# A change to a kernel

A Trainium2 kernel in raw Bass for eight cores. Each change is traced through the code before it is run; then its result is given, and at the end why.

## The inputs

From the reference program:

~~~python
D_MODEL = 1024
BATCH = 1
SEQ = 1024
DEPTH = 1
N_MIXERS = 2
N_CONV_LAYERS = (DEPTH + N_MIXERS - 1) // N_MIXERS
N_ATTN_LAYERS = DEPTH // N_MIXERS
CONV_KERNEL = 31
CONV_EXPAND = 2
HEAD_DIM = 128
HEADS_PER_GROUP = D_MODEL // HEAD_DIM
DILATED_GROUPS = ((128, 1), (512, 4), (2048, 16))
N_GROUPS = len(DILATED_GROUPS)
N_TOTAL_HEADS = N_GROUPS * HEADS_PER_GROUP
GROUP_WIDTH = HEADS_PER_GROUP * HEAD_DIM
QKV_WIDTH = N_GROUPS * 3 * GROUP_WIDTH
BLOCK = 128
ALIBI_MAX = 8.0
D_FF = 2816
FFN_KERNEL = 3
EPS = 1e-6
kernel_name = "hybrid_conformer_dilated_attn_convffn"
_drawn_inputs = setup_inputs
def setup_inputs(seed: int = 0) -> dict:
    key = jax.random.key(seed)
    ks = jax.random.split(key, 24)
    f32 = jnp.float32
    nrm = lambda k, shape, scale: jax.random.normal(k, shape, f32) * scale
    D, Lc, La = D_MODEL, N_CONV_LAYERS, N_ATTN_LAYERS
    return {
        "x": jax.random.normal(ks[0], (BATCH, SEQ, D), f32),
        "norm_mix": 1.0 + nrm(ks[1], (DEPTH, D), 0.02),
        "norm_ffn": 1.0 + nrm(ks[2], (DEPTH, D), 0.02),
        "cm_w_in": nrm(ks[3], (Lc, D, CONV_EXPAND * D), D ** -0.5),
        "cm_b_in": nrm(ks[4], (Lc, CONV_EXPAND * D), 0.02),
        "cm_dw": nrm(ks[5], (Lc, CONV_KERNEL, D), CONV_KERNEL ** -0.5),
        "cm_dw_b": nrm(ks[6], (Lc, D), 0.02),
        "cm_ln_g": 1.0 + nrm(ks[7], (Lc, D), 0.02),
        "cm_ln_b": nrm(ks[8], (Lc, D), 0.02),
        "cm_w_out": nrm(ks[9], (Lc, D, D), D ** -0.5),
        "cm_b_out": nrm(ks[10], (Lc, D), 0.02),
        "at_w_qkv": nrm(ks[11], (La, D, QKV_WIDTH), D ** -0.5),
        "at_q_norm": 1.0 + nrm(ks[12], (La, N_TOTAL_HEADS, HEAD_DIM), 0.02),
        "at_k_norm": 1.0 + nrm(ks[13], (La, N_TOTAL_HEADS, HEAD_DIM), 0.02),
        "at_w_out": nrm(ks[14], (La, GROUP_WIDTH, D), GROUP_WIDTH ** -0.5),
        "ff_w_up": nrm(ks[15], (DEPTH, D, 2 * D_FF), D ** -0.5),
        "ff_dw": nrm(ks[16], (DEPTH, FFN_KERNEL, 2 * D_FF), FFN_KERNEL ** -0.5),
        "ff_dw_b": nrm(ks[17], (DEPTH, 2 * D_FF), 0.02),
        "ff_w_down": nrm(ks[18], (DEPTH, D_FF, D), D_FF ** -0.5),
    }
def setup_inputs(seed=0):
    import zlib
    import numpy as np
    out = dict(_drawn_inputs(seed))
    spreads = {}
    factors = {'norm_mix': 4.163,
     'norm_ffn': 4.129,
     'cm_b_in': 4.276,
     'cm_ln_g': 4.179,
     'cm_ln_b': 5.058,
     'cm_b_out': 3.004,
     'ff_dw_b': 4.381,
     'cm_dw_b': 5.21}
    for name, (base, spread) in spreads.items():
        noise = np.random.default_rng([zlib.crc32(name.encode()), seed]).standard_normal(out[name].shape)
        drawn = base * np.exp(spread * noise) if base else spread * noise
        out[name] = __import__('jax').numpy.asarray(drawn.astype(out[name].dtype))
    for name, factor in factors.items():
        out[name] = (out[name] * factor).astype(out[name].dtype)
    return out
~~~

## The kernel

This version passes the check below. Parts that the changes do not touch are left out, as marked.

~~~python
from contextlib import ExitStack
import concourse.bass as bass
from concourse import mybir
F32 = mybir.dt.float32
F32R = mybir.dt.float32r
ALU = mybir.AluOpType
ACT = mybir.ActivationFunctionType
P = 128
EPS = 1e-6
CORES = 8
PE_TILE, PE_TAPS = 6, 23
def column_layout(KT, TAPS, NP, FFK):
    at, n = {}, 0
    for name, size in (("norm_mix", KT), ("norm_ffn", KT), ("b_in", 2 * KT), ("dw_b", KT), ("ln_g", KT), ("ln_b", KT),
                       ("b_out", KT), ("halo_mask", FFK - 1), ("dw", KT * TAPS), ("ff_dw", 2 * NP * FFK),
                       ("ff_dw_b", 2 * NP)):
        at[name] = n
        n += size
    return at, n
def conformer_ffn_core(nc, x, early_in, cols_in, diag_in, gate_in, value_in, w_in, w_out, w_up, w_down, out, TAPS, FFK):
    T, D = out.shape
    KT = D // P
    NP = w_up.shape[0]
    W = x.shape[2] * 2 // KT
    TC = T + FFK - 1
    PAD = TAPS - 1
    HALO = W - T
    assert HALO == PAD + FFK - 1 and T == P and KT == 8 and w_in.shape[0] == KT - 1
    at, NCOLS = column_layout(KT, TAPS, NP, FFK)
    EARLY = at["dw"]
    FIRST_TAPS = (18, 19, 18, 19, 18, 19, PE_TAPS, 20)
    DVE_TILES = tuple(c for c in range(KT) if c != PE_TILE)
    POOL_SUMS = [0]
    for taps in FIRST_TAPS:
        POOL_SUMS.append(POOL_SUMS[-1] + TAPS - taps - 1)
    PRODUCTS_BEFORE = (0, 6, 19, 31, 44, 56, 69, 77)
    SQUARES_AFTER = (83, 89)
    GLU_AT = {0: {16: 1}, 1: {15: 2}, 2: {13: 3}, 3: {11: 4}, 4: {8: 5}, 5: {6: 6}}
    JOIN_AT, JOIN_POOL_AT = 1, 5
    RING = 6
    RMS1_AFTER = 3
    LOAD_COLS, LOADS, KEEP_WARM, KEEP_WARM_CONV = 512, 9, 13, 9
    PACED_IN, PACE = 3, 4
    POOL_SCALED = (slice(4, 6), slice(6, 8))
    RESIDUALS_FIRST = 4
    SQUARES_FOLDED = {3: (1, 2, 3), 4: (4,), 5: (5,), 6: (6,)}
    SHIFT_TILES, SHIFT_AFTER = (0, 1, 2), 5
    SHIFT_PRODUCT = 66
    SHIFTED_LATE, SHIFT_AT = 5, (5, 11)
    STATS = (0, 1, 2, 3, 4, 5, 6, 7)
    BIG, SMALL = 8, 8
    CH = 1
    LAG = 2
    WD = LAG + 1
    NCH = KT // CH
    SUMMED = 2
    UNFOLDED = (4, 6)
    HALVES = (slice(0, KT // 2), slice(KT // 2, KT))
    B_GATE, B_A, B_STAT, B_PECONV = 0, 2, 7, 0
    B_IDLE = 5
    B_CONV = (4, 5)
    B_MEAN, B_VAR, B_RMS2 = 6, 7, 4
    B_OUT = (0, 1, 2, 3, 4, 5, 4, 5)
    B_DOWN = 6
    UP_BANKS = 6
    ctx = ExitStack()
    with ctx:
        def sb(name, shape, dt=F32):
            return ctx.enter_context(nc.sbuf_tensor(name, shape, dt))
        def sem(name):
            return ctx.enter_context(nc.semaphore(name))
        xT = sb("xT", [P, KT, W])
        sq = sb("sq", [P, KT, W])
        xg = sb("xg", [P, KT, W])
        first_tile = sb("first_tile", [P, 2, W])
        hT = sb("hT", [P, KT, W])
        uT = sb("uT", [P, KT, W])
        vT = sb("vT", [P, KT, TC])
        zT = sb("zT", [P, KT, TC])
        x2T = sb("x2T", [P, KT, TC])
        std = sb("std", [P, W])
        rstd = sb("rstd", [P, W])
        sig = sb("sig", [P, 2, W])
        prods = sb("prods", [P, RING, TC])
        pool_acc = sb("pool_acc", [P, 2, TC])
        pool_sum = sb("pool_sum", [P, 2, TC])
        pe_part = sb("pe_part", [P, TC])
        neg_shift = sb("neg_shift", [P, TC])
        off_sq = sb("off_sq", [P, TC])
        var = sb("var", [P, TC])
        cols = sb("cols", [P, NCOLS])
        ones = sb("ones", [P, P])
        ident = sb("ident", [P, P])
        counts = sb("counts", [P, LOAD_COLS], mybir.dt.int32)
        spread = sb("spread", [P, LOAD_COLS], F32R)
        zeros = sb("zeros", [P, W])
        eps = sb("eps", [P, 1])
        unread = sb("unread", [P, 1])
        diag = sb("diag", [P, PE_TAPS, P])
        big = sb("big", [P, BIG, 2, KT, P])
        small = sb("small", [P, SMALL, D])
        wd_hi = sb("wd_hi", [P, WD, D], F32R)
        wd_lo = sb("wd_lo", [P, WD, D], F32R)
        y_g = sb("y_g", [P, 2, T])
        y_v = sb("y_v", [P, 2, T])
# ... lines 106 to 110 left out
        ps = ctx.enter_context(nc.psum_tensor("ps", [P, 8, 512], F32))
        def col(name, n=0):
            o = at[name] + n
            return cols[:, o:o + 1]
        def tap_col(c, j):
            return col("dw", c * TAPS + j)
        x_loaded = [sem(f"x_loaded{n}") for n in range(2)]
        cols_loaded, taps_loaded, stored = sem("cols_loaded"), sem("taps_loaded"), sem("stored")
        gate0_loaded = [sem(f"gate0_loaded{n}") for n in range(2)]
        big_loaded = [sem(f"big_loaded{n}") for n in range(BIG)]
        small_loaded = [sem(f"small_loaded{n}") for n in range(SMALL)]
        zeros_ready = sem("zeros_ready")
        ones_ready, ident_zero, ident_ready = sem("ones_ready"), sem("ident_zero"), sem("ident_ready")
        diag_loaded = sem("diag_loaded")
        counts_ready, spread_ready = sem("counts_ready"), sem("spread_ready")
        x_squared = sem("x_squared")
        x_folded, rms1_summed, std1_ready, rstd1_ready, h1_ready, h1_pool_ready = (
            sem("x_folded"), sem("rms1_summed"), sem("std1_ready"), sem("rstd1_ready"), sem("h1_ready"),
            sem("h1_pool_ready"))
        xg_ready, first_scaled = sem("xg_ready"), sem("first_scaled")
        gate_done, a_done, sig_raw, sig_ready, glu_ready = (
            sem("gate_done"), sem("a_done"), sem("sig_raw"), sem("sig_ready"), sem("glu_ready"))
        dve_tap = [sem("dve_tap_even"), sem("dve_tap_odd")]
        dve_conv, dve_joined, product_ready, pool_tap, pe_conv, pe_conv_out = (
            sem("dve_conv"), sem("dve_joined"), sem("product_ready"), sem("pool_tap"), sem("pe_conv"),
            sem("pe_conv_out"))
        shift_summed, shift_ready, shifted, part_shifted, v_squared, off_ready, squares_ready = (
            sem("shift_summed"), sem("shift_ready"), sem("shifted"), sem("part_shifted"), sem("v_squared"),
            sem("off_ready"), sem("squares_ready"))
        off_squared, centred, var_ready, std_ready, rstd_ready, scaled, z_ready = (
            sem("off_squared"), sem("centred"), sem("var_ready"), sem("std_ready"),
            sem("rstd_ready"), sem("scaled"), sem("z_ready"))
        out_done, x2_ready, x2_squared, x2_folded, rms2_summed, std2_ready, rstd2_raw, rstd2_ready, h2_ready = (
            sem("out_done"), sem("x2_ready"), sem("x2_squared"), sem("x2_folded"), sem("rms2_summed"),
            sem("std2_ready"), sem("rstd2_raw"), sem("rstd2_ready"), sem("h2_ready"))
# ... lines 146 to 150 left out
            sem("silu_ready"), sem("act_ready"), sem("act_hi_ready"), sem("act_lo_ready"), sem("wd_hi_ready"),
            sem("wd_lo_ready"), sem("down_done"))
        summed = [sem(f"summed{n}") for n in range(2)]
        out_ready = [sem(f"out_ready{n}") for n in range(2)]
        def conv_slot(n, e):
            return ps[:, B_CONV[n % 2], e * 256:e * 256 + TC]
        shifted_ready, squared = {PE_TILE: (pe_conv_out, 1)}, {}
        for n, c in enumerate(DVE_TILES):
            shifted_ready[c] = (shifted, 1) if c < SHIFTED_LATE else (dve_conv, n + 1)
        for c in range(KT):
            squared[c] = max(c - SHIFTED_LATE + 2, 1)
        def up_tile(p, half):
            return first_tile[:, half, 0:TC] if p == 0 else ps[:, (2 * p + half) % UP_BANKS, 0:TC]
        block = ctx.enter_context(nc.Block())
        @block.sync
        def _(sp):
            def load_big(n, src):
                sp.dma_start(big[:, n % BIG].rearrange("p g k c -> p (g k c)"), src).then_inc(big_loaded[n % BIG], 16)
            def load_small(n, src):
                sp.dma_start(small[:, n % SMALL], src).then_inc(small_loaded[n % SMALL], 16)
            for n, k in enumerate(HALVES):
                sp.dma_start(xT[:, k, :].rearrange("p k w -> p (k w)"), x[n]).then_inc(x_loaded[n], 16)
            sp.dma_start(big[:, 0, 0, HALVES[1]].rearrange("p k c -> p (k c)"), gate_in[1]).then_inc(gate0_loaded[1], 16)
            sp.dma_start(big[:, 0, 1].rearrange("p k c -> p (k c)"), value_in).then_inc(big_loaded[0], 16)
            sp.dma_start(cols[:, EARLY:], cols_in).then_inc(taps_loaded, 16)
            for c in range(1, KT):
                load_big(c, w_in[c - 1])
            sp.dma_start(diag[:, :, :].rearrange("p j c -> p (j c)"), diag_in).then_inc(diag_loaded, 16)
            for m in range(KT):
                load_small(m, w_out[m])
            for p in range(BIG):
                sp.wait_ge(a_done, p + 1)
                load_big(KT + p, w_up[p])
            for p in range(SMALL):
                sp.wait_ge(out_done, p + 1)
                load_small(KT + p, w_down[p])
            for p in range(NP - SMALL):
                if p + BIG < NP:
                    sp.wait_ge(up_v, p + 1)
                    load_big(KT + BIG + p, w_up[p + BIG])
                sp.wait_ge(wd_lo_ready, p + 1)
                load_small(KT + SMALL + p, w_down[p + SMALL])
            sp.wait_ge(out_ready[0], 1)
            sp.dma_start(out[:, 0:D // 2], out_sb[:, 0:D // 2]).then_inc(stored, 16)
            sp.wait_ge(stored, 2 * 16)
        @block.gpsimd
        def _(pool):
            g = nc.gpsimd
            g.iota(counts[:, :], pattern=[[7919, LOAD_COLS]], base=-4194304, channel_multiplier=40503).then_inc(counts_ready, 1)
            g.memset(ones[:, :], 1.0 / D).then_inc(ones_ready, 1)
            g.memset(eps[:, :], EPS).then_inc(ones_ready, 1)
            g.memset(ident[:, :], 0.0).then_inc(ident_zero, 1)
            g.memset(zeros[:, :], 0.0).then_inc(zeros_ready, 1)
            pool.wait_ge(ident_zero, 1)
            g.affine_select(out=ident[:, :], in_=ident[:, :], compare_op=ALU.not_equal, fill=1.0, base=0,
                            pattern=[[-1, P]], channel_multiplier=1).then_inc(ident_ready, 1)
            pool.wait_ge(xg_ready, KT)
            pool.wait_ge(rstd1_ready, 1)
            for tiles in POOL_SCALED:
                g.tensor_tensor(hT[:, tiles, :], xg[:, tiles, :], rstd[:, :].unsqueeze(1).broadcast_to([P, 2, W]),
                                ALU.mult).then_inc(h1_pool_ready, 1)
            number = 0
            for c in range(KT):
                count = TAPS - FIRST_TAPS[c]
                for i in range(2, count + 1):
                    pool.wait_ge(product_ready, number + min(i + 1, count))
                    summed_so_far = POOL_SUMS[c] + (i - 2 if i == count else max(i - 3, 0))
                    if summed_so_far:
                        pool.wait_ge(pool_tap, summed_so_far)
                    acc = pool_acc[:, i % 2, :]
                    if i < count:
                        before = prods[:, (number + i - 2) % RING, :] if i < 4 else acc
                        ins = g.tensor_tensor(acc, before, prods[:, (number + i) % RING, :], ALU.add)
                    else:
                        n = DVE_TILES.index(c) if c != PE_TILE else 0
                        if n >= 2:
                            pool.wait_ge(dve_conv, n - 1)
                        dst = pe_part[:, :] if c == PE_TILE else pool_sum[:, n % 2, :]
                        ins = g.tensor_tensor(dst, pool_acc[:, 0, :], pool_acc[:, 1, :], ALU.add)
                    ins.then_inc(pool_tap, 1)
                number += count
                if c == PE_TILE:
                    pool.wait_ge(shift_ready, 1)
                    pool.wait_ge(pool_tap, POOL_SUMS[c + 1])
                    g.tensor_tensor(pe_part[:, :], pe_part[:, :], neg_shift[:, :], ALU.add).then_inc(part_shifted, 1)
            pool.wait_ge(h2_ready, KT)
            for p in range(NP):
                pool.wait_ge(wd_hi_ready, p + 1)
                g.tensor_tensor(wd_lo[:, p % WD, :], small[:, p % SMALL, :], wd_hi[:, p % WD, :].bitcast(F32),
                                ALU.subtract).then_inc(wd_lo_ready, 1)
        @block.scalar
        def _(a):
# ... lines 243 to 246 left out
            def load_table(func):
                s.activation(unread[:, :], eps[:, :], func)
# ... lines 249 to 251 left out
            for k in range(KT):
                if k == KT // 2:
                    a.wait_ge(x_loaded[1], 16)
                s.activation(xg[:, k, :], xT[:, k, :], ACT.Copy, scale=col("norm_mix", k)).then_inc(xg_ready, 1)
            a.wait_ge(rms1_summed, 1)
            s.activation(std[:, :], ps[:, B_STAT, 0:W], ACT.Sqrt, bias=eps[:, :]).then_inc(std1_ready, 1)
            load_table(ACT.Sigmoid)
            def sigmoid(c):
# ... lines 260 to 270 left out
                s.activation(sig[:, c % 2, 0:HALO], sig[:, c % 2, 0:HALO], ACT.Copy,
                             scale=col("halo_mask")).then_inc(sig_ready, 1)
            products = [(c, i) for c in range(KT) for i in range(TAPS - FIRST_TAPS[c])]
            def product(number):
                c, i = products[number]
                j = FIRST_TAPS[c] + i
                if i == 0:
                    a.wait_ge(glu_ready, c + 1)
                if number >= RING:
                    m, k = products[number - RING]
                    a.wait_ge(pool_tap, POOL_SUMS[m] + (k - 1 if k >= 2 else k + 1))
                s.activation(prods[:, number % RING, :], uT[:, c, j:j + TC], ACT.Copy,
                             scale=tap_col(c, j)).then_inc(product_ready, 1)
            def shift():
                a.wait_ge(shift_summed, 1)
                s.activation(neg_shift[:, :], ps[:, B_MEAN, 0:TC], ACT.Copy,
                             scale=-KT / len(SHIFT_TILES)).then_inc(shift_ready, 1)
            def square(first, end):
                a.wait_ge(*shifted_ready[end - 1])
                s.activation(sq[:, first:end, 0:TC], vT[:, first:end, :], ACT.Square).then_inc(v_squared, 1)
            a.wait_ge(taps_loaded, 16)
            ends = PRODUCTS_BEFORE[1:] + (len(products),)
            for c in range(KT):
                sigmoid(c)
                for number in range(PRODUCTS_BEFORE[c], ends[c]):
                    product(number)
                    if number == SHIFT_PRODUCT:
                        shift()
                    if number == SQUARES_AFTER[0]:
                        square(0, SHIFTED_LATE)
                    if number == SQUARES_AFTER[1]:
                        square(SHIFTED_LATE, SHIFTED_LATE + 1)
            load_table(ACT.Sqrt)
            for c in range(SHIFTED_LATE + 1, KT):
                if c == PE_TILE:
                    a.wait_ge(pe_conv, 1)
                    s.activation(vT[:, c, :], ps[:, B_PECONV, 0:TC], ACT.Identity, bias=col("dw_b", c)).then_inc(pe_conv_out, 1)
                square(c, c + 1)
            a.wait_ge(off_ready, 1)
            s.activation(off_sq[:, :], ps[:, B_MEAN, 0:TC], ACT.Square).then_inc(off_squared, 1)
            a.wait_ge(var_ready, 1)
            s.activation(std[:, 0:TC], var[:, :], ACT.Sqrt, bias=eps[:, :]).then_inc(std_ready, 1)
            for k in range(KT):
                a.wait_ge(scaled, k // CH + 1)
                s.activation(zT[:, k, :], vT[:, k, :], ACT.Silu, scale=col("ln_g", k),
                             bias=col("ln_b", k)).then_inc(z_ready, 1)
            load_table(ACT.Sqrt)
            for m in range(KT):
                a.wait_ge(x2_ready, m + 1)
                s.activation(sq[:, m, 0:TC], x2T[:, m, :], ACT.Square).then_inc(x2_squared, 1)
                s.activation(xg[:, m, 0:TC], x2T[:, m, :], ACT.Copy, scale=col("norm_ffn", m)).then_inc(x2g_ready, 1)
            a.wait_ge(rms2_summed, 1)
            s.activation(std[:, 0:TC], ps[:, B_RMS2, 0:TC], ACT.Sqrt, bias=eps[:, :]).then_inc(std2_ready, 1)
            def split_down(p):
                a.wait_ge(small_loaded[p % SMALL], 16 * (p // SMALL + 2))
                if p >= WD:
                    a.wait_ge(down_done, p - WD + 1)
                s.activation(wd_hi[:, p % WD, :], small[:, p % SMALL, :], ACT.Copy).then_inc(wd_hi_ready, 1)
            for p in range(NP):
                split_down(p)
                for half, y, done, first in ((0, y_g, up_g, g_first), (1, y_v, up_v, v_first)):
                    f = p + half * NP
                    if p == 0:
                        a.wait_ge(first_up_ready, half + 1)
                    else:
                        a.wait_ge(done, p + 1)
                    if p >= 2:
                        a.wait_ge(act_ready, p - 1)
                    s.activation(y[:, p % 2, :], up_tile(p, half)[:, FFK - 1:], ACT.Identity,
                                 scale=col("ff_dw", (FFK - 1) * 2 * NP + f), bias=col("ff_dw_b", f)).then_inc(first, 1)
                a.wait_ge(g_taps, p + 1)
                s.activation(silu_g[:, p % 2, :], y_g[:, p % 2, :], ACT.Silu).then_inc(silu_ready, 1)
                a.wait_ge(act_ready, p + 1)
                if p > LAG:
                    a.wait_ge(down_done, p - LAG)
                s.activation(act_hi[:, p % (LAG + 1), :], act[:, p % 2, :], ACT.Copy).then_inc(act_hi_ready, 1)
            a.wait_ge(summed[1], 1)
            s.activation(out_sb[:, D // 2:], ps[:, B_DOWN + 1, :], ACT.Copy).then_inc(out_ready[1], 1)
            a.wait_ge(out_ready[1], 1)
            a.dma_start(out[:, D // 2:], out_sb[:, D // 2:]).then_inc(stored, 16)
        @block.vector
        def _(dve):
            v = nc.vector
            dve.wait_ge(counts_ready, 1)
            v.tensor_scalar(spread[:, :], counts[:, :], 0.6180339, None, ALU.mult).then_inc(spread_ready, 1)
            def square(tiles):
                v.tensor_tensor(sq[:, tiles, :], xT[:, tiles, :], xT[:, tiles, :], ALU.mult).then_inc(x_squared, 1)
            dve.wait_ge(x_loaded[0], 16)
            square(HALVES[0])
            dve.wait_ge(x_squared, 1)
            v.tensor_tensor(sq[:, 0:SUMMED, :], sq[:, 0:SUMMED, :], sq[:, SUMMED:2 * SUMMED, :],
                            ALU.add).then_inc(x_folded, 1)
            dve.wait_ge(x_loaded[1], 16)
            for k in UNFOLDED:
                square(slice(k, k + 2))
            def scale_first(half, bank, done):
                dve.wait_ge(done, 1)
                v.tensor_tensor(first_tile[:, half, :], ps[:, bank, 0:W], rstd[:, :],
                                ALU.mult).then_inc(first_scaled, 1)
            def scale_x(tiles):
                v.tensor_tensor(hT[:, tiles, :], xg[:, tiles, :], rstd[:, :].unsqueeze(1).broadcast_to([P, KT // 2, W]),
                                ALU.mult).then_inc(h1_ready, 1)
            def glu(c):
                dve.wait_ge(sig_ready, c + 1)
                if c == 0:
                    dve.wait_ge(first_scaled, 2)
                    value = first_tile[:, 1, :]
                else:
                    dve.wait_ge(a_done, c + 1)
                    value = ps[:, B_A + c % 2, 0:W]
                v.scalar_tensor_tensor(out=uT[:, c, :], in0=value, scalar=col("b_in", c),
                                       in1=sig[:, c % 2, :], op0=ALU.add, op1=ALU.mult).then_inc(glu_ready, 1)
            next_glu = [0]
            def glu_up_to(c):
                while next_glu[0] <= c:
                    glu(next_glu[0])
                    next_glu[0] += 1
# ... lines 388 to 396 left out
            def join(n, ends):
                c = DVE_TILES[n]
                for e in range(2):
                    dve.wait_ge(dve_tap[e], ends[e])
                other = conv_slot(n, FIRST_TAPS[c] % 2)
                v.tensor_tensor(vT[:, c, :], vT[:, c, :], other, ALU.add).then_inc(dve_joined, 1)
            def join_pool(n):
                c = DVE_TILES[n]
                dve.wait_ge(dve_joined, n + 1)
                dve.wait_ge(pool_tap, POOL_SUMS[c + 1])
                v.tensor_tensor(vT[:, c, :], vT[:, c, :], pool_sum[:, n % 2, :], ALU.add).then_inc(dve_conv, 1)
# ... lines 408 to 422 left out
                        ins = v.tensor_scalar(acc, src, w, col("dw_b", c), ALU.mult, ALU.add)
# ... lines 424 to 449 left out
            def over_tiles(ap, width=TC):
                return ap.unsqueeze(1).broadcast_to([P, CH, width])
# ... lines 452 to 508 left out
        def _(pe):
            mm = nc.tensor.matmul
            def keep_busy(times):
                for n in range(times):
                    mm(ps[:, B_IDLE, 0:LOAD_COLS], spread[:, 0:P], spread[:, :], start=True, stop=True)
            def rest(bank, width):
                mm(ps[:, bank, 0:width], zeros[:, 0:P], zeros[:, 0:width], start=False, stop=False)
            pe.wait_ge(spread_ready, 1)
            keep_busy(LOADS)
            pe.wait_ge(zeros_ready, 1)
# ... lines 519 to 522 left out
            def rms1():
                for n, first in enumerate(UNFOLDED):
                    pe.wait_ge(x_squared, n + 2)
                    for k in (first, first + 1):
                        ins = mm(ps[:, B_STAT, 0:W], ones[:, :], sq[:, k, :], start=False, stop=(k == KT - 1))
                ins.then_inc(rms1_summed, 1)
            for c in range(KT):
                for half, bank, signal in ((0, B_GATE, gate_done), (1, B_A, a_done)):
                    if c or half:
                        pe.wait_ge(big_loaded[c], 16)
                    if c >= 2:
                        pe.wait_ge(glu_ready, c - 1)
                    for k in range(KT):
                        if c == half == 0:
                            pe.wait_ge(gate0_loaded[k * 2 // KT], 16)
# ... lines 538 to 546 left out
                        if c == half == 0 and k == RMS1_AFTER:
                            rms1()
                    ins.then_inc(signal, 1)
                if c == SHIFT_AFTER:
                    pe.wait_ge(dve_conv, len(SHIFT_TILES))
                    for k in SHIFT_TILES:
                        ins = mm(ps[:, B_MEAN, 0:TC], ones[:, :], vT[:, k, :], start=(k == SHIFT_TILES[0]),
                                 stop=(k == SHIFT_TILES[-1]))
                    ins.then_inc(shift_summed, 1)
            def stats():
                for c in STATS:
                    start, stop = c == STATS[0], c == STATS[-1]
                    if c == PE_TILE:
                        keep_busy(KEEP_WARM_CONV)
                    if c not in SHIFT_TILES:
                        pe.wait_ge(*shifted_ready[c])
                        off = mm(ps[:, B_MEAN, 0:TC], ones[:, :], vT[:, c, :], start=(c == off_tiles[0]), stop=stop)
                    pe.wait_ge(v_squared, squared[c])
                    squares = mm(ps[:, B_VAR, 0:TC], ones[:, :], sq[:, c, 0:TC], start=start, stop=stop)
                    if stop:
                        off.then_inc(off_ready, 1)
                        squares.then_inc(squares_ready, 1)
            off_tiles = [c for c in STATS if c not in SHIFT_TILES]
            pe.wait_ge(diag_loaded, 16)
            pe.wait_ge(glu_ready, PE_TILE + 1)
            for j in range(PE_TAPS):
                mm(ps[:, B_PECONV, 0:TC], diag[:, j, :], uT[:, PE_TILE, j:j + TC], start=(j == 0), stop=False)
            pe.wait_ge(ident_ready, 1)
            pe.wait_ge(part_shifted, 1)
            mm(ps[:, B_PECONV, 0:TC], ident[:, :], pe_part[:, :], start=False, stop=True).then_inc(pe_conv, 1)
            pe.wait_ge(shift_ready, 1)
            stats()
            keep_busy(KEEP_WARM)
            def out_tile(m, k):
                ins = mm(ps[:, B_OUT[m], 0:TC], small[:, m, k * P:(k + 1) * P], zT[:, k, :],
                         start=(k == 0), stop=(k == KT - 1))
                if k == KT - 1:
                    ins.then_inc(out_done, 1)
            for m in range(KT):
                pe.wait_ge(small_loaded[m], 16)
# ... lines 587 to 595 left out
            def residual(tiles):
                for k in tiles:
                    pe.wait_ge(x2_ready, k + 1)
                    n = k * P % 512
                    mm(ps[:, B_DOWN + k * P // 512, n:n + P], x2T[:, k, FFK - 1:], ident[:, :], start=(n == 0), stop=False,
                       is_transpose=True, skip_group_check=True)
# ... lines 602 to 642 left out
def kernel(x, norm_mix, norm_ffn, cm_w_in, cm_b_in, cm_dw, cm_dw_b, cm_ln_g, cm_ln_b, cm_w_out, cm_b_out,
# ... lines 644 to 648 left out
    taps, ffk, ff = cm_dw.shape[1], ff_dw.shape[1], ff_w_down.shape[1]
# ... lines 650 to 652 left out
    def columns(vec):
        return np.asarray(vec).reshape(-1, P).T
    w_in = np.asarray(cm_w_in)[0].reshape(kt, P, 2, kt, P)[:, :, ::-1].transpose(3, 1, 2, 0, 4).reshape(kt, P, -1)
    w_out = np.asarray(cm_w_out)[0].reshape(kt, P, kt, P).transpose(2, 1, 0, 3).reshape(kt, P, -1)
    w_up = np.asarray(ff_w_up)[0].reshape(kt, P, 2, npair, P).transpose(3, 1, 2, 0, 4).reshape(npair, P, -1)
    w_down = np.asarray(ff_w_down)[0].reshape(npair, P, d)
    gate, value = w_in[0][:, :d].reshape(P, 2, d // 2).transpose(1, 0, 2), w_in[0][:, d:]
    dw = np.asarray(cm_dw)[0].reshape(taps, kt, P).transpose(2, 1, 0)
    diag = np.zeros((P, PE_TAPS, P), np.float32)
    diag[np.arange(P), :, np.arange(P)] = dw[:, PE_TILE, :PE_TAPS]
    shared = {k: np.ascontiguousarray(v) for k, v in
              (("diag", diag.reshape(P, -1)), ("gate", gate), ("value", value), ("w_in", w_in[1:]), ("w_out", w_out), ("w_up", w_up), ("w_down", w_down))}
    x_padded = np.concatenate([np.zeros((halo, d), np.float32), np.asarray(x)[0]], axis=0)
    in_maps = []
    for core in range(CORES):
        mask = np.full((P, ffk - 1), 0.0 if core == 0 else 1.0, np.float32)
        table = np.concatenate(
            [columns(norm_mix), columns(norm_ffn), columns(cm_b_in), columns(cm_dw_b), columns(cm_ln_g),
# ... lines 671 to 677 left out
    aps = {k: nc.dram_tensor(f"in_{k}", v.shape, F32, kind="ExternalInput").ap() for k, v in arrays.items()}
    out = nc.dram_tensor("out", (t, d), F32, kind="ExternalOutput").ap()
# ... lines 680 to 684 left out
~~~

## The check

Each version is built for the chip and then run in the instruction-level simulator with its race detector on. The run must end, and the outputs must be finite and agree with the reference within bounds. A version can fail by a data race, a semaphore race, a deadlock, NaN or inf, wrong values, a read of memory that it has not written, or a refusal by the build. The simulator fills memory that was never written with NaN and refuses most reads of bytes that still belong to an earlier tile.

## Change 1, to the kernel above

~~~diff
--- before.py
+++ after.py
@@ -8,7 +8,8 @@
 P = 128
 EPS = 1e-6
 CORES = 8
-PE_TILE, PE_TAPS = 6, 23
+PE_TILES = (6, 7)
+SHIFTS, GROUP = 4, 32
 def column_layout(KT, TAPS, NP, FFK):
     at, n = {}, 0
     for name, size in (("norm_mix", KT), ("norm_ffn", KT), ("b_in", 2 * KT), ("dw_b", KT), ("ln_g", KT), ("ln_b", KT),
@@ -28,25 +29,31 @@
     assert HALO == PAD + FFK - 1 and T == P and KT == 8 and w_in.shape[0] == KT - 1
     at, NCOLS = column_layout(KT, TAPS, NP, FFK)
     EARLY = at["dw"]
-    FIRST_TAPS = (18, 19, 18, 19, 18, 19, PE_TAPS, 20)
-    DVE_TILES = tuple(c for c in range(KT) if c != PE_TILE)
+    ROUNDS = -(-TAPS // SHIFTS)
+    GROUPS = P // GROUP
+    SPAN = TC + SHIFTS * (ROUNDS - 1)
+    assert SPAN + SHIFTS - 1 == W + 1
+    FIRST_TAPS = (18, 18, 18, 18, 18, 18, TAPS, TAPS)
+    DVE_TILES = tuple(c for c in range(KT) if c not in PE_TILES)
     POOL_SUMS = [0]
     for taps in FIRST_TAPS:
-        POOL_SUMS.append(POOL_SUMS[-1] + TAPS - taps - 1)
-    PRODUCTS_BEFORE = (0, 6, 19, 31, 44, 56, 69, 77)
-    SQUARES_AFTER = (83, 89)
-    GLU_AT = {0: {16: 1}, 1: {15: 2}, 2: {13: 3}, 3: {11: 4}, 4: {8: 5}, 5: {6: 6}}
+        POOL_SUMS.append(POOL_SUMS[-1] + max(TAPS - taps - 1, 0))
+    PRODUCTS_BEFORE = (0, 5, 15, 25, 35, 45, 55, 66)
+    SQUARES_AFTER = (62, 74)
+    SQUARED_LATE = (4, 5, 6, 7)
+    COPIES_AFTER = (70, 77)
+    GLU_AT = {0: {16: 1}, 1: {15: 2}, 2: {11: 3}, 3: {7: 4}, 4: {4: 5}, 5: {3: 6, 11: 7}}
     JOIN_AT, JOIN_POOL_AT = 1, 5
     RING = 6
     RMS1_AFTER = 3
-    LOAD_COLS, LOADS, KEEP_WARM, KEEP_WARM_CONV = 512, 9, 13, 9
+    LOAD_COLS, LOADS, KEEP_WARM = 512, 9, 13
     PACED_IN, PACE = 3, 4
     POOL_SCALED = (slice(4, 6), slice(6, 8))
     RESIDUALS_FIRST = 4
     SQUARES_FOLDED = {3: (1, 2, 3), 4: (4,), 5: (5,), 6: (6,)}
-    SHIFT_TILES, SHIFT_AFTER = (0, 1, 2), 5
-    SHIFT_PRODUCT = 66
-    SHIFTED_LATE, SHIFT_AT = 5, (5, 11)
+    SHIFT_TILES, SHIFT_AFTER = (0, 1, 2), 4
+    SHIFT_PRODUCT = 46
+    SHIFTED_LATE, SHIFT_AT = 4, (4, 11)
     STATS = (0, 1, 2, 3, 4, 5, 6, 7)
     BIG, SMALL = 8, 8
     CH = 1
@@ -56,7 +63,8 @@
     SUMMED = 2
     UNFOLDED = (4, 6)
     HALVES = (slice(0, KT // 2), slice(KT // 2, KT))
-    B_GATE, B_A, B_STAT, B_PECONV = 0, 2, 7, 0
+    B_GATE, B_A, B_STAT, B_PECONV = 0, 2, 7, ((6, 256), (0, 0))
+    SPREAD_AT = (160, 320)
     B_IDLE = 5
     B_CONV = (4, 5)
     B_MEAN, B_VAR, B_RMS2 = 6, 7, 4
@@ -74,7 +82,7 @@
         xg = sb("xg", [P, KT, W])
         first_tile = sb("first_tile", [P, 2, W])
         hT = sb("hT", [P, KT, W])
-        uT = sb("uT", [P, KT, W])
+        uT = sb("uT", [P, KT, W + 1])
         vT = sb("vT", [P, KT, TC])
         zT = sb("zT", [P, KT, TC])
         x2T = sb("x2T", [P, KT, TC])
@@ -84,19 +92,19 @@
         prods = sb("prods", [P, RING, TC])
         pool_acc = sb("pool_acc", [P, 2, TC])
         pool_sum = sb("pool_sum", [P, 2, TC])
-        pe_part = sb("pe_part", [P, TC])
+        shifts = sb("shifts", [P, len(PE_TILES), GROUPS, SPAN])
         neg_shift = sb("neg_shift", [P, TC])
         off_sq = sb("off_sq", [P, TC])
         var = sb("var", [P, TC])
         cols = sb("cols", [P, NCOLS])
         ones = sb("ones", [P, P])
         ident = sb("ident", [P, P])
-        counts = sb("counts", [P, LOAD_COLS], mybir.dt.int32)
         spread = sb("spread", [P, LOAD_COLS], F32R)
         zeros = sb("zeros", [P, W])
         eps = sb("eps", [P, 1])
         unread = sb("unread", [P, 1])
-        diag = sb("diag", [P, PE_TAPS, P])
+        diag = sb("diag", [P, len(PE_TILES), ROUNDS * GROUPS * GROUP])
+        counts = diag[:, 0, 0:LOAD_COLS].bitcast(mybir.dt.int32)
         big = sb("big", [P, BIG, 2, KT, P])
         small = sb("small", [P, SMALL, D])
         wd_hi = sb("wd_hi", [P, WD, D], F32R)
@@ -121,7 +129,7 @@
         small_loaded = [sem(f"small_loaded{n}") for n in range(SMALL)]
         zeros_ready = sem("zeros_ready")
         ones_ready, ident_zero, ident_ready = sem("ones_ready"), sem("ident_zero"), sem("ident_ready")
-        diag_loaded = sem("diag_loaded")
+        diag_loaded = [sem(f"diag_loaded{n}") for n in range(len(PE_TILES))]
         counts_ready, spread_ready = sem("counts_ready"), sem("spread_ready")
         x_squared = sem("x_squared")
         x_folded, rms1_summed, std1_ready, rstd1_ready, h1_ready, h1_pool_ready = (
@@ -134,9 +142,9 @@
         dve_conv, dve_joined, product_ready, pool_tap, pe_conv, pe_conv_out = (
             sem("dve_conv"), sem("dve_joined"), sem("product_ready"), sem("pool_tap"), sem("pe_conv"),
             sem("pe_conv_out"))
-        shift_summed, shift_ready, shifted, part_shifted, v_squared, off_ready, squares_ready = (
-            sem("shift_summed"), sem("shift_ready"), sem("shifted"), sem("part_shifted"), sem("v_squared"),
-            sem("off_ready"), sem("squares_ready"))
+        shift_summed, shift_ready, shifted, v_squared, off_ready, squares_ready, edge_ready, spread_out, copied = (
+            sem("shift_summed"), sem("shift_ready"), sem("shifted"), sem("v_squared"),
+            sem("off_ready"), sem("squares_ready"), sem("edge_ready"), sem("spread_out"), sem("copied"))
         off_squared, centred, var_ready, std_ready, rstd_ready, scaled, z_ready = (
             sem("off_squared"), sem("centred"), sem("var_ready"), sem("std_ready"),
             sem("rstd_ready"), sem("scaled"), sem("z_ready"))
@@ -154,11 +162,12 @@
         out_ready = [sem(f"out_ready{n}") for n in range(2)]
         def conv_slot(n, e):
             return ps[:, B_CONV[n % 2], e * 256:e * 256 + TC]
-        shifted_ready, squared = {PE_TILE: (pe_conv_out, 1)}, {}
+        shifted_ready = {c: (pe_conv_out, n + 1) for n, c in enumerate(PE_TILES)}
         for n, c in enumerate(DVE_TILES):
             shifted_ready[c] = (shifted, 1) if c < SHIFTED_LATE else (dve_conv, n + 1)
-        for c in range(KT):
-            squared[c] = max(c - SHIFTED_LATE + 2, 1)
+        squared = {c: 1 for c in range(SHIFTED_LATE)}
+        for n, c in enumerate(SQUARED_LATE):
+            squared[c] = n + 2
         def up_tile(p, half):
             return first_tile[:, half, 0:TC] if p == 0 else ps[:, (2 * p + half) % UP_BANKS, 0:TC]
         block = ctx.enter_context(nc.Block())
@@ -175,7 +184,9 @@
             sp.dma_start(cols[:, EARLY:], cols_in).then_inc(taps_loaded, 16)
             for c in range(1, KT):
                 load_big(c, w_in[c - 1])
-            sp.dma_start(diag[:, :, :].rearrange("p j c -> p (j c)"), diag_in).then_inc(diag_loaded, 16)
+            sp.wait_ge(spread_ready, 1)
+            for n in range(len(PE_TILES)):
+                sp.dma_start(diag[:, n], diag_in[n]).then_inc(diag_loaded[n], 16)
             for m in range(KT):
                 load_small(m, w_out[m])
             for p in range(BIG):
@@ -196,11 +207,13 @@
         @block.gpsimd
         def _(pool):
             g = nc.gpsimd
-            g.iota(counts[:, :], pattern=[[7919, LOAD_COLS]], base=-4194304, channel_multiplier=40503).then_inc(counts_ready, 1)
+            g.iota(counts, pattern=[[7919, LOAD_COLS]], base=-4194304, channel_multiplier=40503).then_inc(counts_ready, 1)
             g.memset(ones[:, :], 1.0 / D).then_inc(ones_ready, 1)
             g.memset(eps[:, :], EPS).then_inc(ones_ready, 1)
             g.memset(ident[:, :], 0.0).then_inc(ident_zero, 1)
             g.memset(zeros[:, :], 0.0).then_inc(zeros_ready, 1)
+            for c in PE_TILES:
+                g.memset(uT[:, c, W:], 0.0).then_inc(edge_ready, 1)
             pool.wait_ge(ident_zero, 1)
             g.affine_select(out=ident[:, :], in_=ident[:, :], compare_op=ALU.not_equal, fill=1.0, base=0,
                             pattern=[[-1, P]], channel_multiplier=1).then_inc(ident_ready, 1)
@@ -222,17 +235,13 @@
                         before = prods[:, (number + i - 2) % RING, :] if i < 4 else acc
                         ins = g.tensor_tensor(acc, before, prods[:, (number + i) % RING, :], ALU.add)
                     else:
-                        n = DVE_TILES.index(c) if c != PE_TILE else 0
+                        n = DVE_TILES.index(c)
                         if n >= 2:
                             pool.wait_ge(dve_conv, n - 1)
-                        dst = pe_part[:, :] if c == PE_TILE else pool_sum[:, n % 2, :]
+                        dst = pool_sum[:, n % 2, :]
                         ins = g.tensor_tensor(dst, pool_acc[:, 0, :], pool_acc[:, 1, :], ALU.add)
                     ins.then_inc(pool_tap, 1)
                 number += count
-                if c == PE_TILE:
-                    pool.wait_ge(shift_ready, 1)
-                    pool.wait_ge(pool_tap, POOL_SUMS[c + 1])
-                    g.tensor_tensor(pe_part[:, :], pe_part[:, :], neg_shift[:, :], ALU.add).then_inc(part_shifted, 1)
             pool.wait_ge(h2_ready, KT)
             for p in range(NP):
                 pool.wait_ge(wd_hi_ready, p + 1)
@@ -288,6 +297,15 @@
             def square(first, end):
                 a.wait_ge(*shifted_ready[end - 1])
                 s.activation(sq[:, first:end, 0:TC], vT[:, first:end, :], ACT.Square).then_inc(v_squared, 1)
+            def pe_out(c):
+                n = PE_TILES.index(c)
+                a.wait_ge(pe_conv, n + 1)
+                bank, at_col = B_PECONV[n]
+                s.activation(vT[:, c, :], ps[:, bank, at_col:at_col + TC], ACT.Identity,
+                             bias=col("dw_b", c)).then_inc(pe_conv_out, 1)
+            def copy_shifts(n):
+                a.wait_ge(spread_out, n + 1)
+                s.activation(shifts[:, n], ps[:, 0:GROUPS, SPREAD_AT[n]:SPREAD_AT[n] + SPAN], ACT.Copy).then_inc(copied, 1)
             a.wait_ge(taps_loaded, 16)
             ends = PRODUCTS_BEFORE[1:] + (len(products),)
             for c in range(KT):
@@ -299,12 +317,13 @@
                     if number == SQUARES_AFTER[0]:
                         square(0, SHIFTED_LATE)
                     if number == SQUARES_AFTER[1]:
-                        square(SHIFTED_LATE, SHIFTED_LATE + 1)
+                        square(SQUARED_LATE[0], SQUARED_LATE[0] + 1)
+                    if number in COPIES_AFTER:
+                        copy_shifts(COPIES_AFTER.index(number))
             load_table(ACT.Sqrt)
-            for c in range(SHIFTED_LATE + 1, KT):
-                if c == PE_TILE:
-                    a.wait_ge(pe_conv, 1)
-                    s.activation(vT[:, c, :], ps[:, B_PECONV, 0:TC], ACT.Identity, bias=col("dw_b", c)).then_inc(pe_conv_out, 1)
+            for c in SQUARED_LATE[1:]:
+                if c in PE_TILES:
+                    pe_out(c)
                 square(c, c + 1)
             a.wait_ge(off_ready, 1)
             s.activation(off_sq[:, :], ps[:, B_MEAN, 0:TC], ACT.Square).then_inc(off_squared, 1)
@@ -352,7 +371,7 @@
         def _(dve):
             v = nc.vector
             dve.wait_ge(counts_ready, 1)
-            v.tensor_scalar(spread[:, :], counts[:, :], 0.6180339, None, ALU.mult).then_inc(spread_ready, 1)
+            v.tensor_scalar(spread[:, :], counts, 0.6180339, None, ALU.mult).then_inc(spread_ready, 1)
             def square(tiles):
                 v.tensor_tensor(sq[:, tiles, :], xT[:, tiles, :], xT[:, tiles, :], ALU.mult).then_inc(x_squared, 1)
             dve.wait_ge(x_loaded[0], 16)
@@ -378,7 +397,7 @@
                 else:
                     dve.wait_ge(a_done, c + 1)
                     value = ps[:, B_A + c % 2, 0:W]
-                v.scalar_tensor_tensor(out=uT[:, c, :], in0=value, scalar=col("b_in", c),
+                v.scalar_tensor_tensor(out=uT[:, c, 0:W], in0=value, scalar=col("b_in", c),
                                        in1=sig[:, c % 2, :], op0=ALU.add, op1=ALU.mult).then_inc(glu_ready, 1)
             next_glu = [0]
             def glu_up_to(c):
@@ -526,8 +545,39 @@
                     for k in (first, first + 1):
                         ins = mm(ps[:, B_STAT, 0:W], ones[:, :], sq[:, k, :], start=False, stop=(k == KT - 1))
                 ins.then_inc(rms1_summed, 1)
+            def spread_shifts(n):
+                c, first = PE_TILES[n], SPREAD_AT[n]
+                if n == 0:
+                    pe.wait_ge(ident_ready, 1)
+                    pe.wait_ge(edge_ready, len(PE_TILES))
+                pe.wait_ge(glu_ready, c + 1)
+                for s in range(SHIFTS):
+                    to = slice(s * GROUP, (s + 1) * GROUP)
+                    for g in range(GROUPS):
+                        rows = slice(g * GROUP, (g + 1) * GROUP)
+                        ins = mm(ps[to, g, first:first + SPAN], ident[rows, rows], uT[rows, c, s:s + SPAN],
+                                 start=True, stop=True, skip_group_check=True)
+                ins.then_inc(spread_out, 1)
+            def convolve(n, rounds):
+                bank, first = B_PECONV[n]
+                if rounds[0] == 0:
+                    pe.wait_ge(diag_loaded[n], 16)
+                    pe.wait_ge(shift_ready, 1)
+                    mm(ps[:, bank, first:first + TC], ident[:, :], neg_shift[:, :], start=True, stop=False,
+                       skip_group_check=True)
+                    pe.wait_ge(copied, n + 1)
+                for q in rounds:
+                    for g in range(GROUPS):
+                        to, m = slice(g * GROUP, (g + 1) * GROUP), (q * GROUPS + g) * GROUP
+                        ins = mm(ps[to, bank, first:first + TC], diag[:, n, m:m + GROUP],
+                                 shifts[:, n, g, q * SHIFTS:q * SHIFTS + TC], start=False, stop=(q == ROUNDS - 1),
+                                 skip_group_check=True)
+                if rounds[-1] == ROUNDS - 1:
+                    ins.then_inc(pe_conv, 1)
             for c in range(KT):
                 for half, bank, signal in ((0, B_GATE, gate_done), (1, B_A, a_done)):
+                    if c == KT - 1 and half:
+                        spread_shifts(0)
                     if c or half:
                         pe.wait_ge(big_loaded[c], 16)
                     if c >= 2:
@@ -556,8 +606,6 @@
             def stats():
                 for c in STATS:
                     start, stop = c == STATS[0], c == STATS[-1]
-                    if c == PE_TILE:
-                        keep_busy(KEEP_WARM_CONV)
                     if c not in SHIFT_TILES:
                         pe.wait_ge(*shifted_ready[c])
                         off = mm(ps[:, B_MEAN, 0:TC], ones[:, :], vT[:, c, :], start=(c == off_tiles[0]), stop=stop)
@@ -567,14 +615,10 @@
                         off.then_inc(off_ready, 1)
                         squares.then_inc(squares_ready, 1)
             off_tiles = [c for c in STATS if c not in SHIFT_TILES]
-            pe.wait_ge(diag_loaded, 16)
-            pe.wait_ge(glu_ready, PE_TILE + 1)
-            for j in range(PE_TAPS):
-                mm(ps[:, B_PECONV, 0:TC], diag[:, j, :], uT[:, PE_TILE, j:j + TC], start=(j == 0), stop=False)
-            pe.wait_ge(ident_ready, 1)
-            pe.wait_ge(part_shifted, 1)
-            mm(ps[:, B_PECONV, 0:TC], ident[:, :], pe_part[:, :], start=False, stop=True).then_inc(pe_conv, 1)
-            pe.wait_ge(shift_ready, 1)
+            convolve(0, range(ROUNDS // 2))
+            spread_shifts(1)
+            convolve(0, range(ROUNDS // 2, ROUNDS))
+            convolve(1, range(ROUNDS))
             stats()
             keep_busy(KEEP_WARM)
             def out_tile(m, k):
@@ -658,10 +702,14 @@
     w_down = np.asarray(ff_w_down)[0].reshape(npair, P, d)
     gate, value = w_in[0][:, :d].reshape(P, 2, d // 2).transpose(1, 0, 2), w_in[0][:, d:]
     dw = np.asarray(cm_dw)[0].reshape(taps, kt, P).transpose(2, 1, 0)
-    diag = np.zeros((P, PE_TAPS, P), np.float32)
-    diag[np.arange(P), :, np.arange(P)] = dw[:, PE_TILE, :PE_TAPS]
+    rounds = -(-taps // SHIFTS)
+    diag = np.zeros((len(PE_TILES), SHIFTS, GROUP, rounds, P // GROUP, GROUP), np.float32)
+    row = np.arange(GROUP)
+    for n, c in enumerate(PE_TILES):
+        for j in range(taps):
+            diag[n, j % SHIFTS, row, j // SHIFTS, :, row] = dw[:, c, j].reshape(-1, GROUP).T
     shared = {k: np.ascontiguousarray(v) for k, v in
-              (("diag", diag.reshape(P, -1)), ("gate", gate), ("value", value), ("w_in", w_in[1:]), ("w_out", w_out), ("w_up", w_up), ("w_down", w_down))}
+              (("diag", diag.reshape(len(PE_TILES), P, -1)), ("gate", gate), ("value", value), ("w_in", w_in[1:]), ("w_out", w_out), ("w_up", w_up), ("w_down", w_down))}
     x_padded = np.concatenate([np.zeros((halo, d), np.float32), np.asarray(x)[0]], axis=0)
     in_maps = []
     for core in range(CORES):
~~~

### Trace

1. Hunks in order.
 - Constants: PE_TILES (6, 7), SHIFTS 4, GROUP 32; ROUNDS = 8, SPAN = 130 + 28 = 158; new schedules for products, squares, GLU and shift.
 - `B_PECONV` becomes bank 6 column 256 and bank 0 column 0; `SPREAD_AT` is 160 and 320.
 - `uT` is one column wider; `shifts` replaces `pe_part`; `diag` is [P, 2, 1024]; `counts` is a view of `diag`.
 - Semaphores: `diag_loaded` becomes two; `edge_ready`, `spread_out`, `copied` arrive; `part_shifted` goes.
 - SP waits `spread_ready` before the diag loads. Pool zeroes the edge column and loses the PE branch.
 - ACT gains `pe_out` and `copy_shifts`; DVE uses `counts` and `uT[:, c, 0:W]`.
 - PE gains `spread_shifts` and `convolve` and drops the old tap loop and one `keep_busy`. The host rebuilds `diag`.

2. Shapes. TC = 130, W = 160. The assert reads 158 + 3 = 161 = W + 1, true. `uT[rows, c, s:s + SPAN]` ends at 161 for s = 3, the new width. `shifts[..., q*4 : q*4+130]` ends at 158 for q = 7. The spreads fill columns 160..317 and 320..477 of 512. All are in range.

3. Space. `shifts` adds 5056 B and `uT` 32 B; `pe_part` frees 520, `counts` 2048, and `diag` 11776 − 8192 = 3584. The total falls by 1064 B.

4. Does the arithmetic give the convolution? The spread puts uT[32g+r, s+t] at partition 32s+r, bank g. In `convolve`, round q reads it at 4q+t, so the tap is 4q+s. The host writes `diag[n, j % SHIFTS, row, j // SHIFTS, :, row]`. The slice separates the advanced indices, so the target is (32, 4), the shape of `reshape(-1, GROUP).T`. Flattened, the partition is 32s+row and the column (q*4+g)*32+row, equal to `m` + row. Tap 31 has weight zero and its extra column is zeroed; `pe.wait_ge(edge_ready, len(PE_TILES))` precedes the read. Values agree.

5. Do the accumulation bits survive? The identity matmul has `start=True` over 128 partitions and sets 130 columns; the 32-partition pieces then add with `start=False`. Spread 1 falls inside convolve 0, but it clears banks 0..3 while convolve 0 lives in bank 6. Stats restart bank 6 at c = 3, after convolve 0 has ended; the Trainium skill says only bits are cleared, so columns 256..385 keep their data for `pe_out(6)`.

6. Operand legality. `ident[rows, rows]` starts at partitions 0, 32, 64, 96 and outputs at the same set; the tensor engine page allows these as tile positions. Different row tiles of one tiling mode must not write one bank and quadrant together: row tile g writes only `ps[to, g, ...]`, which is bank g. `convolve` uses all 128 rows and differs only by column tile. `copy_shifts` is an fp32 PSUM read on ACT, legal.

7. Is the alias safe? Pool's iota writes `counts`, DVE waits `counts_ready` and reads, and SP waits `spread_ready` before overwriting `diag`. PE waits `diag_loaded[n]`, 16. That closes it.

8. Product and pool counts. Thirteen products for each of six tiles give 78; tiles 6 and 7 give none, and the `range(2, 1)` loop is empty. POOL_SUMS grows by 12 per tile and stays at 72. Product 45 reuses slot 39 and waits POOL_SUMS[3] + 1 = 37, Pool's first add of tile 3, which reads that product. Good.

9. Deadlock around the shift. PE after c = 4 waits `dve_conv` 3. Tile 2's pool sum needs products through 38, all before sigmoid 5, which sits ahead of product 45. So PE proceeds, gate 5 follows, and `shift()` after product 46 finds its sum. Square 0..3 after product 62 needs `shifted`, at DVE tile 4 step 11, whose visible needs (shift, GLU 5) are met. Part of that DVE loop is left out.

10. Deadlock around the spreads. Spread 0 needs GLU 6: sigmoid 6 precedes product 55 and a_done is 7. Copy 0 follows product 70. Sigmoid 7 needs gate 7, issued before spread 0. Square 4 after product 74 needs `dve_conv` 5, joined in tile 5 after GLU 6. GLU 7 needs a_done 8, issued after spread 0. Convolve 0 needs `copied` 1; spread 1 needs `glu_ready` 8; copy 1 follows product 77; convolve 1 needs `copied` 2. No cycle.

11. Stats counts. Squares are signalled as 1 for tiles 0..3, then 2, 3, 4, 5 for tiles 4..7, matching `squared`. `pe_conv_out` reaches 1 and 2 as `shifted_ready` asks. The removed `part_shifted` wait is replaced by `shift_ready` before `neg_shift` is read.

12. Are bytes reused before being read? Spread 1 uses other columns and follows `copied` 1. Bank 0 columns 0..129 were gate 6, read before GLU 6. `out_tile` in bank 0 follows stats, which waited `pe_conv_out` 2. No byte overlap is unordered.

13. Are banks shared without order? Some are. Sigmoid 7 should read gate bank 1 (its body is partly left out) while spread 0 may write bank 1 from column 160. Copy 0 reads bank 3 with no wait on A7's matmuls or GLU 7's read at columns 0..159. Convolve 1's identity matmul writes bank 0 before `pe.wait_ge(copied, n + 1)`, while copy 1 may read columns 320 up. `pe_out(6)` reads bank 6 beside the stats matmuls. The PSUM page makes simultaneous access by two engines to one bank and quadrant an error even at disjoint columns, so this is a real exposure.

14. How likely is an overlap in time? A7 follows spread 0 immediately, while copy 0 stands four products after sigmoid 7's first one. Between spread 1 and convolve 1 stand sixteen matmuls of 130 fp32 columns, and ACT copies 632 columns. `pe_out(6)` can run during convolve 1's 32 matmuls, before stats touch bank 6. Each pair tends to fall apart in time, though nothing guarantees it.

15. Weighing. Values, space, bits, waits and byte ordering all close. The riskiest new access is copy 0's four-bank read; its bytes are closed by `a.wait_ge(spread_out, n + 1)`, but its bank is not. A pass is the likelier forecast, with a bank conflict as the main rival.

Verdict before the run: it passes the check (chance of passing: 60 in 100).

### Result

The version failed with a data race.

~~~text
PsumBankConflict: PSUM bank conflict (core 0): PE WRITE(ps) and the earlier Activation READ(ps) both use PSUM bank 1, partitions 0-31, and nothing orders them: the earlier instruction is Activation instruction #96 and engine PE is only synchronized with Activation instructions through #83.
Prior Instruction I-638 : ACT Activation wait:S[glu_ready]>=6 out=[dt.float32@sig_set+160:[[320, 128], [1, 160]]] in=[dt.float32@ps_set+512:[[4096, 128], [1, 160]], dt.float32@cols_set+31:[[490, 128], [1, 1]], 1, 0] func=ActivationFunctionType.Sigmoid  update:S[sig_raw]++1
Current Instruction I-1929 :  PE Matmult out=[dt.float32@ps_set+672:[[4096, 32], [1, 158]]] in=[dt.float32@uT_set+42182:[[1288, 32], [1, 158]], dt.float32@ident_set+4128:[[128, 32], [1, 32]]] start_tensor_calc=True stop_tensor_calc=True tile_size=(32, 32) tile_position=(32, 0) 
~~~

## Trying a fix

Step 13 found it: the `Activation READ` at `ps_set+512`, updating `sig_raw`, is sigmoid 7 on bank 1; the `PE WRITE` at `+672` is spread 0 at column 160. Waits on `sig_ready`, `glu_ready`, an earlier `copied` and `pe_conv_out` close its four pairs.

~~~diff
--- before.py
+++ after.py
@@ -306,4 +306,5 @@
             def copy_shifts(n):
                 a.wait_ge(spread_out, n + 1)
+                a.wait_ge(glu_ready, KT)
                 s.activation(shifts[:, n], ps[:, 0:GROUPS, SPREAD_AT[n]:SPREAD_AT[n] + SPAN], ACT.Copy).then_inc(copied, 1)
             a.wait_ge(taps_loaded, 16)
@@ -552,4 +553,5 @@
                     pe.wait_ge(edge_ready, len(PE_TILES))
                 pe.wait_ge(glu_ready, c + 1)
+                pe.wait_ge(sig_ready, KT)
                 for s in range(SHIFTS):
                     to = slice(s * GROUP, (s + 1) * GROUP)
@@ -564,7 +566,7 @@
                     pe.wait_ge(diag_loaded[n], 16)
                     pe.wait_ge(shift_ready, 1)
+                    pe.wait_ge(copied, n + 1)
                     mm(ps[:, bank, first:first + TC], ident[:, :], neg_shift[:, :], start=True, stop=False,
                        skip_group_check=True)
-                    pe.wait_ge(copied, n + 1)
                 for q in rounds:
                     for g in range(GROUPS):
@@ -608,4 +610,5 @@
                     start, stop = c == STATS[0], c == STATS[-1]
                     if c not in SHIFT_TILES:
+                        pe.wait_ge(pe_conv_out, 1)
                         pe.wait_ge(*shifted_ready[c])
                         off = mm(ps[:, B_MEAN, 0:TC], ones[:, :], vT[:, c, :], start=(c == off_tiles[0]), stop=stop)
~~~

Spread 0 now follows sigmoid 7, copy 0 follows A7 and GLU 7, convolve 1 follows copy 1, and the stats matmuls in bank 6 follow `pe_out(6)`. No buffer grows. The risk is deadlock: sigmoid 7 needs gate 7 and products through 65, and GLU 7 needs A7 and pool sums through tile 4, so no cycle shows. Left-out DVE lines remain the main doubt. Chance of passing: 83 in 100.

The patched version passed the check.

The run confirms that the added waits remove the reported conflict and let the kernel end with agreeing values; the patched version was not run on a chip. This is a cure. The three hunks beyond spread 0 were not tested alone. The message shows that sigmoid 7 also waits `glu_ready` 6; product 65, the first of tile 5, waits that count already, so it adds no new need. The patch gives up spread 0 and A7 overlapping sigmoid 7.

## Why change 1 failed

The deciding rule is the PSUM page's in the Trainium skill: two engines may not be in one bank and quadrant together, even at disjoint columns. Before the change, PE returned to a gate bank two tiles later, behind `pe.wait_ge(glu_ready, c - 1)`, which put the earlier sigmoid first.

On a chip an overlap raises `PSUM_COLLISION` and can spoil the read; whether these two meet in time is not run.

The trace in hindsight. Step 13 named the exact pair: "Sigmoid 7 should read gate bank 1 ... while spread 0 may write bank 1". Steps 14 and 15 went wrong: "Each pair tends to fall apart in time" was taken as protection, although the check runs a race detector that asks for an order. For this pair step 14 gave no separation at all; it spoke of A7 and copy 0. The printed `pe.wait_ge(glu_ready, c + 1)` with c = 6, placed after gate 7, orders sigmoid 6 and leaves sigmoid 7 free.

Step 15's "its bank is not" conceded an unordered bank, but for copy 0, and step 15 still forecast a pass. It also called copy 0's read the riskiest access, while the reported pair is spread 0 against sigmoid 7. The other exposures of step 13 are unordered by the printed waits too, and the patched version gives each a wait. The recounted sums of steps 2, 3 and 8 hold.

To carry over. When a change parks new PSUM data in the unused columns of a bank, find the semaphore that orders it against every other engine's access to that bank and quadrant. An unordered pair is a fault under this check however far apart the timing seems.
